# A change to a kernel

A Trainium2 kernel in Tile for eight cores. Each change is traced through the code before it is run; then its result is given, and at the end why.

## The inputs

From the reference program:

~~~python
D_MODEL = 1024
BATCH = 1
SEQ = 1024
DEPTH = 1
GRID_W = 64
N_HEADS_A = 8
HEAD_DIM = 64
W_ATTN = N_HEADS_A * HEAD_DIM
WIN_H = 8
WIN_W = 16
N_BLOCKS_B = 8
BLOCK_W = 64
W_LRU = N_BLOCKS_B * BLOCK_W
CONV_W = 4
C_LRU = 8.0
SPLITS = (W_ATTN, W_ATTN, W_ATTN, W_ATTN, W_LRU, W_LRU, D_MODEL, D_MODEL)
D_IN = sum(SPLITS)
ALPHA = (2 * DEPTH) ** 0.25
BETA = (8 * DEPTH) ** -0.25
LN_EPS = 1e-5
kernel_name = "hybrid_natten_rglru_deepnorm_encoder"
_drawn_inputs = setup_float32
def setup_float32(seed: int = 0) -> dict:
    key = jax.random.key(0)
    ks = jax.random.split(key, 16)
    f32 = jnp.float32
    D = D_MODEL
    x = jax.random.normal(ks[0], (BATCH, SEQ, D), f32)
    emb_ln_g = 1.0 + 0.01 * jax.random.normal(ks[1], (D,), f32)
    emb_ln_b = 0.01 * jax.random.normal(ks[2], (D,), f32)
    w_in = jax.random.normal(ks[3], (DEPTH, D, D_IN), f32) * D ** -0.5
    rpb = 0.1 * jax.random.normal(ks[4], (DEPTH, N_HEADS_A, 2 * WIN_H - 1, 2 * WIN_W - 1), f32)
    conv_w = jax.random.normal(ks[5], (DEPTH, CONV_W, W_LRU), f32) * CONV_W ** -0.5
    conv_b = 0.01 * jax.random.normal(ks[6], (DEPTH, W_LRU), f32)
    lru_gate_w = jax.random.normal(ks[7], (DEPTH, 2, 2, N_BLOCKS_B, BLOCK_W, BLOCK_W), f32) * BLOCK_W ** -0.5
    lru_gate_b = 0.01 * jax.random.normal(ks[8], (DEPTH, 2, 2, N_BLOCKS_B, BLOCK_W), f32)
    a_c = jax.random.uniform(ks[9], (DEPTH, 2, W_LRU), f32, 0.9, 0.999)
    a_base = a_c ** (1.0 / C_LRU)
    lru_lambda = jnp.log(a_base) - jnp.log1p(-a_base)
    w_branch_attn = jax.random.normal(ks[10], (DEPTH, W_ATTN, D), f32) * (W_ATTN ** -0.5) * BETA
    w_branch_lru = jax.random.normal(ks[11], (DEPTH, W_LRU, D), f32) * (W_LRU ** -0.5) * BETA
    b_merge = 0.01 * jax.random.normal(ks[12], (DEPTH, 2, D), f32)
    w_out = jax.random.normal(ks[13], (DEPTH, D, D), f32) * (D ** -0.5) * BETA
    ln_g = 1.0 + 0.01 * jax.random.normal(ks[14], (DEPTH, D), f32)
    ln_b = 0.01 * jax.random.normal(ks[15], (DEPTH, D), f32)
    return {"x": x, "emb_ln_g": emb_ln_g, "emb_ln_b": emb_ln_b, "w_in": w_in, "rpb": rpb,
            "conv_w": conv_w, "conv_b": conv_b, "lru_gate_w": lru_gate_w, "lru_gate_b": lru_gate_b,
            "lru_lambda": lru_lambda, "w_branch_attn": w_branch_attn, "w_branch_lru": w_branch_lru,
            "b_merge": b_merge, "w_out": w_out, "ln_g": ln_g, "ln_b": ln_b}
def setup_float32(seed=0):
    import zlib
    import numpy as np
    out = dict(_drawn_inputs(seed))
    spreads = {}
    factors = {'emb_ln_g': 5.257,
     'emb_ln_b': 4.091,
     'rpb': 8.0,
     'conv_b': 5.943,
     'lru_gate_b': 64.0,
     'w_branch_attn': 3.997,
     'b_merge': 35.963,
     'ln_g': 33.115,
     'ln_b': 32.956}
    for name, (base, spread) in spreads.items():
        noise = np.random.default_rng([zlib.crc32(name.encode()), seed]).standard_normal(out[name].shape)
        drawn = base * np.exp(spread * noise) if base else spread * noise
        out[name] = __import__('jax').numpy.asarray(drawn.astype(out[name].dtype))
    for name, factor in factors.items():
        out[name] = (out[name] * factor).astype(out[name].dtype)
    return out
def setup_inputs():
    return {k: jnp.asarray(v).astype(jnp.bfloat16) for k, v in setup_float32(0).items()}
~~~

## The kernel

This version passes the check below. Parts that the changes do not touch are left out, as marked.

~~~python
import contextlib
import math
import ml_dtypes
import numpy as np
import concourse.bass as bass
import concourse.tile as tile
from concourse import mybir
from concourse.replica_groups import get_cc_xor_peer_info
F32 = mybir.dt.float32
BF = mybir.dt.bfloat16
ACT = mybir.ActivationFunctionType
OP = mybir.AluOpType
AX = mybir.AxisListType
ALPHA = 2.0 ** 0.25
# ... lines 15 to 17 left out
GROUPS = [list(range(8))]
# ... lines 19 to 29 left out
    rs = np.clip(np.arange(rows) - 4, 0, 8)
    cs = np.clip(np.arange(cols) - 8, 0, 48)
    q = np.zeros((64, rows, cols), np.float32)
    k = np.zeros((64, rows, cols), np.float32)
    for a in range(9):
        q[a] = (rs == a)[:, None]
        kr = np.arange(rows)
        k[a] = np.where((kr >= a) & (kr < a + 8), 0.0, BIG)[:, None]
    for a in range(49):
        q[9 + a] = (cs == a)[None, :]
        kc = np.arange(cols)
        k[9 + a] = np.where((kc >= a) & (kc < a + 16), 0.0, BIG)[None, :]
    q = q.reshape(64, 2, 8, 4, 16)[:, :, ::-1, :, ::-1].transpose(0, 1, 3, 2, 4)
    return np.ascontiguousarray(q.reshape(64, 1024)).astype(ml_dtypes.bfloat16), k.reshape(64, 1024).astype(ml_dtypes.bfloat16)
def _route(arm, r, xor):
    p = get_cc_xor_peer_info(arm.logical, xor)
    return r ^ xor, p.peer_pid, p.peer_routing_id, p.peer_dma_mask
def _split_masks(routes):
    far = [i for i, t in enumerate(routes) if t[3] != 0xFFFF]
    near = [i for i, t in enumerate(routes) if t[3] == 0xFFFF]
    used = 0
    masks = [0] * len(routes)
    for i in far + near:
        n = 0
        for e in range(16):
            if n < 2 and (routes[i][3] >> e) & 1 and not (used >> e) & 1:
                masks[i] |= 1 << e
                used |= 1 << e
                n += 1
        assert n == 2
    return masks
def _ap(t, offset, dims):
    return bass.AP(t, offset, dims)
def kernel(tc, ins, outs):
    nc = tc.nc
    out = outs[0]
    x = ins["x"]
    w_in = ins["w_in"]
    ET = mybir.EngineType
    def hd(a):
        return a.tensor if isinstance(a, bass.AP) else a
    qm_np, km_np = _mask_tables()
    bf = ml_dtypes.bfloat16
    ident_d = nc.inline_tensor(np.eye(128).astype(bf), name="ident_c")
    qm_d = nc.inline_tensor(qm_np, name="qmask_c")
    km_d = nc.inline_tensor(km_np, name="kmask_c")
    sel = np.zeros((128, 2, 128), np.float32)
    sel[4:6, 0] = 1.0
    sel[0:2, 1] = 1.0
    sel_d = nc.inline_tensor(sel.reshape(128, 256).astype(bf), name="sel_c")
    pid = {}
    with contextlib.ExitStack() as es:
        cp = es.enter_context(tc.sbuf_pool(name="const", bufs=1))
        wk = es.enter_context(tc.sbuf_pool(name="work", bufs=2))
        wk4 = es.enter_context(tc.sbuf_pool(name="work4", bufs=4))
        pm = es.enter_context(tc.psum_pool(name="pmm", bufs=4))
# ... lines 86 to 92 stand in the diff
        wr = T("wr", [128, 3, 8, 128])
        BASES = [2560, 2048, 512, 1024, 0, 1536]
        ident2 = T("ident2", [128, 128])
        ident = ident2[:, :]
        vecs = T("vecs", [32, 128])
        selt = T("selt", [128, 2, 128])
        def xload(t0, n):
            nc.sync.dma_start(xall[:, t0:t0 + n, :], x[0, t0 * 128:(t0 + n) * 128, :].rearrange("(i p) f -> p i f", p=128))
        def wslice(j):
            nc.sync.dma_start(wr[:, j // 2, :, 64 * (j % 2):64 * (j % 2) + 64], w_in[0].rearrange("(k p) c -> p k c", p=128)[:, :, bass.ds(pid["sp"] * 64 + BASES[j], 64)])
        xo = T("xo", [128, 1024])
        PAD = 160
        rpad = dp.tile([1, PAD * 2 + 465], BF, name="rpad")
        rph = ins["rpb"][0, 0].rearrange("a b -> (a b)").unsqueeze(0)
        rt = rpad[:, :]
        pid["act"] = nc.scalar.partition_id()
        nc.scalar.dma_start(xo[:], x[0, bass.ds(pid["act"] * 128, 128), :])
        nc.sync.dma_start(ident2[:], ident_d[:, :])
# ... lines 111 to 118 stand in the diff
        for j in range(2, 4):
            wslice(j)
# ... lines 121 to 130 stand in the diff
        epsc = T("epsc", [128, 4], F32)
        for c, val in enumerate((EPS, EPS / (ALPHA * ALPHA), 1e-30, math.log(0.5))):
            nc.vector.memset(epsc[:, c:c + 1], val)
        u2 = T("u2", [128, 1027])
        nc.gpsimd.memset(u2[:, 0:2], 0.0)
        nc.gpsimd.memset(u2[:, 1024:1027], 0.0)
        gw = T("gw", [128, 2, 128])
        nc.gpsimd.memset(gw[:], 0.0)
        bz = T("bz", [128, 8, 2])
        cw = T("cw", [128, 4])
        for d in range(2):
            nc.gpsimd.dma_start(cw[64 * d:64 * d + 64], _ap(hd(ins["conv_w"]), 0, [[1, 64], [64, 4]]), allow_slow_non_contiguous=True)
        lam = T("lam", [128, 1])
        nc.gpsimd.dma_start(lam[:], ins["lru_lambda"][0].rearrange("a c -> (a c)").unsqueeze(1))
        cb = T("cb", [128, 1])
        nc.gpsimd.dma_start(cb[:], _ap(hd(ins["conv_b"]), 0, [[0, 2], [1, 64], [1, 1]]), allow_slow_non_contiguous=True)
        gb = T("gb", [128, 2])
        qT = T("qT", [128, 1024])
        kT = T("kT", [128, 1024])
        def warmup(n):
# ... lines 151 to 162 stand in the diff
            nc.vector.tensor_copy(vT[:], vps[:])
            nc.vector.tensor_scalar(hb[:], vps[:, 16:32], 0.5, None, OP.mult)
        wrow = T("wrow", [6, 3, 128])
# ... lines 166 to 172 stand in the diff
            nc.vector.scalar_tensor_tensor(wcol[:, c, 2:3], ps[:, 0:1], -1.0, wcol[:, c, 0:1], OP.mult, OP.subtract)
            nc.vector.tensor_copy(wcol[:, c, 3:4], ps[:, 1:2])
        def sums_t(c):
            pst = pt.tile([6, 128], BF, name="tr")
            nc.tensor.transpose(pst[:], wcol[:, c, :], ident)
            nc.vector.tensor_copy(wrow[:, c, :], pst[:])
        xT = T("xT", [128, 8, 1024])
        mvs = T("mvs", [128, 2], F32)
        rstd = T("rstd", [128, 1], F32)
        cols = T("cols", [128, 6])
        rowo = T("rowo", [6, 128])
        rows6 = T("rows6", [6, 1024])
        rsb = T("rsb", [128, 1024], F32)
        def stats_a():
            st = wk.tile([128, 2, 6], F32, name="st")
            for c in range(2):
                nc.vector.bn_stats(st[:, c, :], xo[:, c * 512:(c + 1) * 512])
            nc.vector.bn_aggr(mvs[:], st[:].rearrange("p a b -> p (a b)"))
            lv = wk.tile([128, 1], F32, name="lv")
            nc.scalar.activation(lv[:], mvs[:, 1:2], ACT.Ln, bias=epsc[:, 0:1])
            nc.scalar.activation(rstd[:], lv[:], ACT.Exp, scale=-0.5)
            nc.scalar.activation(cols[:, 3:4], lv[:], ACT.Exp, scale=0.5)
            nc.vector.tensor_copy(cols[:, 0:3:2], mvs[:, 0:1].broadcast_to([128, 2]))
            nc.vector.tensor_tensor(cols[:, 1:2], mvs[:, 0:1], cols[:, 0:1], OP.subtract)
# ... lines 197 to 203 stand in the diff
                (recv,) = cc.sems
                for arm in tc.SwitchCoreId([ET.Pool], n=128):
                    r = arm.logical % 8
                    routes = [_route(arm, r, xr) for xr in range(8)]
                    masks = _split_masks(routes)
                    cc.remote_dma_fused([
                        bass.RemoteDMATransfer(dma_engine_mask=m, src=rowo[:],
# ... lines 211 to 236 stand in the diff
            nc.tensor.matmul(ps[:], wrow[:, c, :], rows6[:, HS[hf]], start=False, stop=True)
        zb = T("zb", [64, 1024])
        szb = T("szb", [64, 1024])
# ... lines 240 to 255 stand in the diff
                src = _ap(ps.tensor, ps[64:128, c0:c0 + 1].offset, [pp, [cstep, 2], [64, 8], [1, 32]])
# ... lines 257 to 268 stand in the diff
            nc.scalar.activation(sza[64:128, sl], za[64:128, sl], ACT.Tanh, scale=0.5)
            nc.gpsimd.tensor_tensor(sza[64:128, sl], sza[64:128, sl], za[64:128, sl], OP.mult)
            nc.gpsimd.tensor_tensor(sza[64:128, sl], sza[64:128, sl], za[64:128, sl], OP.add)
        lsm = T("lsm", [128, 6], F32)
        gbh = T("gbh", [128, 2], F32)
        cbf = T("cbf", [128, 1], F32)
        dg = T("dg", [128, 2, 2, 64])
        def lru_consts_act():
            nc.scalar.activation(lsm[:, 0:1], lam[:], ACT.Abs)
            nc.scalar.activation(lsm[:, 1:2], lsm[:, 0:1], ACT.Exp, scale=-1.0)
            nc.scalar.activation(lsm[:, 2:3], lsm[:, 1:2], ACT.Ln, bias=1.0)
        def lru_consts():
            nc.vector.tensor_scalar(lsm[:, 3:4], lam[:], -1.0, 0.0, OP.mult, OP.max)
            nc.vector.tensor_tensor(lsm[:, 3:4], lsm[:, 3:4], lsm[:, 2:3], OP.add)
            nc.vector.tensor_scalar(lsm[:, 4:5], lsm[:, 3:4], -4.0, None, OP.mult)
            nc.vector.tensor_scalar(lsm[:, 5:6], lsm[:, 3:4], 4.0, None, OP.mult)
            nc.vector.tensor_scalar(gbh[:], gb[:], 0.5, None, OP.mult)
            nc.vector.tensor_copy(cbf[:], cb[:])
            for d in range(2):
                bc = [64, 2, 2, 64]
                nc.gpsimd.tensor_tensor(dg[64 * d:64 * d + 64], ident[64 * d:64 * d + 64, 64 * d:64 * d + 64].unsqueeze(1).unsqueeze(1).broadcast_to(bc),
                                        cw[64 * d:64 * d + 64, d:4:2].unsqueeze(2).unsqueeze(3).broadcast_to(bc), OP.mult)
        uc = T("uc", [128, 1024])
        tr_ = T("th_r", [128, 1024], F32)
        ti = T("th_i", [128, 1024], F32)
        la = T("la", [128, 1024], F32)
        lq = T("lq", [128, 1024], F32)
        lm = T("lm", [128, 1024], F32)
        hh = T("hh", [128, 1024])
        hl = T("hl", [128, 1], F32)
        def lru_conv(hf):
            ps = pm.tile([128, 512], F32, name="mm")
            for j in range(2):
                nc.tensor.matmul(ps[:], dg[:, j, :, :].rearrange("p a b -> p (a b)"), u2[:, hf * 512 + 2 * j:hf * 512 + 2 * j + 512], start=(j == 0), stop=(j == 1))
            nc.vector.tensor_scalar(uc[0:64, HS[hf]], ps[0:64, :], cbf[0:64, :], None, OP.add)
            nc.scalar.activation(uc[64:128, HS[1 - hf]], ps[64:128, ::-1], ACT.Identity, bias=cbf[64:128, :])
        def lru_gate(c, g, dst):
            ps = pm.tile([128, 512], F32, name="mm")
            nc.tensor.matmul(ps[:], gw[:, g, :], uc[:, HS[c]], start=True, stop=True)
            nc.scalar.activation(dst[:, HS[c]], ps[:], ACT.Tanh, scale=0.5, bias=gbh[:, g:g + 1])
        def lru_b(c):
            sl = HS[c]
            nc.scalar.activation(la[:, sl], tr_[:, sl], ACT.Exp, scale=lsm[:, 4:5], bias=lsm[:, 4:5])
            nc.scalar.activation(lq[:, sl], tr_[:, sl], ACT.Tanh, scale=lsm[:, 5:6], bias=lsm[:, 5:6])
            nc.gpsimd.tensor_tensor(lm[:, sl], la[:, sl], la[:, sl], OP.mult)
        def lru_i(c):
            sl = HS[c]
            nc.vector.scalar_tensor_tensor(ti[:, sl], ti[:, sl], 1.0, uc[:, sl], OP.add, OP.mult)
        def lru_m(c):
            sl = HS[c]
            nc.vector.scalar_tensor_tensor(lm[:, sl], lm[:, sl], 1.0, lq[:, sl], OP.add, OP.mult)
        def lru_sq(c):
# ... lines 321 to 331 stand in the diff
                nc.vector.tensor_copy(hl[:], hh[:, 511:512])
        yt = T("yt", [128, 1024])
        def lru_y(hf):
            sl = HS[hf]
# ... lines 336 to 342 stand in the diff
        ub = dp.tile([3, 16, 23 * 32], BF, name="ub")
        def late_small_loads():
            q = nc.gpsimd
            for d in range(2):
                q.dma_start(gb[64 * d:64 * d + 64], _ap(hd(ins["lru_gate_b"]), 128 * d, [[1, 64], [64, 2]]), allow_slow_non_contiguous=True)
# ... lines 348 to 354 stand in the diff
            ut = ub[:, :, :]
# ... lines 356 to 375 stand in the diff
            q.dma_start(lngb[:, 0, :], _ap(hd(ins["ln_g"]), 0, [[0, 128], [1, 1024]]))
            q.dma_start(lngb[:, 1, :], _ap(hd(ins["ln_b"]), 0, [[0, 128], [1, 1024]]))
        va = T("va", [128, 4, 4, 64])
        k3 = kT[:, :].rearrange("p (r c) -> p r c", c=64)
        z3 = sza[:, :].rearrange("p (r c) -> p r c", c=64)
        y3 = yt[:, :].rearrange("p (r c) -> p r c", c=64)
        def v_tr():
            vps2 = pt.tile([128, 4, 4, 64], BF, name="tr")
            for rc in range(4):
                for g in range(4):
                    nc.tensor.transpose(vps2[:, rc, g, :], vTt[64:128, g, 4 * rc:4 * rc + 4, :].rearrange("p r c -> p (r c)"), ident[64:128, 64:128])
            nc.vector.tensor_copy(va[:], vps2[:])
        def att_s(R, g):
            ps = pm.tile([128, 384], F32, name="mm")
            qs = slice(R * 512 + g * 128, R * 512 + g * 128 + 128)
            nc.tensor.matmul(ps[:], qT[:, qs], k3[:, 4 * R:4 * R + 12, K0[g]:K0[g] + 32], start=True, stop=False)
            nc.tensor.matmul(ps[:], ident, bias[:, R * 3 + KIND[g], :], start=False, stop=True)
            mx = wk4.tile([128, 1], F32, name="mx")
            nc.vector.tensor_reduce(mx[:], ps[:], AX.X, OP.max, negate=True)
            p = wk4.tile([128, 384], BF, name="p")
            sm = wk4.tile([128, 1], F32, name="sm")
            nc.scalar.activation(p[:], ps[:], ACT.Exp, bias=mx[:], accum_out=sm[:])
            return p, sm
        def att_n(pair):
            p, sm = pair
            rv = wk4.tile([128, 1], F32, name="rv")
# ... lines 402 to 413 stand in the diff
                nc.tensor.matmul(po[64:128, g, :], va[:, R + c, g, :], pT[:, c, :], start=(c == 0), stop=(c == 2), tile_position=(0, 64))
# ... lines 415 to 446 stand in the diff
        def gate_act(b4):
# ... lines 448 to 455 stand in the diff
            for arm in tc.SwitchCoreId([ET.Pool], n=128):
                r = arm.logical % 8
                routes = [_route(arm, r, xr) for xr in range(8)]
                masks = _split_masks(routes)
                cc.remote_dma_fused([
                    bass.RemoteDMATransfer(dma_engine_mask=m, src=src[p0:p0 + 64, d * 128:(d + 1) * 128],
                                           dst=bass.Dst(dst_t[64 * (r % 2):64 * (r % 2) + 64, r // 2, :], rid=rid, pnc=pnc, write_sem=sem.sem))
                    for (d, pnc, rid, _), m in zip(routes, masks) if d in ranks])
        bps = {}
        def branch_b(hb2):
            pb = pm.tile([128, 4, 128], F32, name="mm")
            for m in range(4):
                mc = hb2 * 4 + m
                for j in range(4):
                    nc.tensor.matmul(pb[:, m, :], wb[:, j, mc * 128:(mc + 1) * 128], ybr[:, j, :], start=(j == 0), stop=(j == 3))
# ... lines 471 to 477 stand in the diff
            pa = pm.tile([128, 4, 128], F32, name="mm")
            for m in range(4):
                mc = hb2 * 4 + m
# ... lines 481 to 598 stand in the diff
        branch_a(0)
        branch_a(1)
        fin = T("fin", [128, 1024])
        st2 = T("st2", [128, 3, 6], F32)
        parts = [(0, 512), (512, 768), (768, 1024)]
        pos = [pm.tile([128, c1 - c0], F32, name="mm") for c0, c1 in parts]
        for kh in range(2):
            for pi, (c0, c1) in enumerate(parts):
                if kh == 0:
                    for kc in range(c0 // 128, c1 // 128):
                        nc.tensor.matmul(pos[pi][:, kc * 128 - c0:kc * 128 - c0 + 128], ho[:, kc, :], ident, start=(kc * 128 == c0), stop=False, skip_group_check=True)
                for k in range(4 * kh, 4 * kh + 4):
                    nc.tensor.matmul(pos[pi][:], mT[:, k, :], wo[:, k, c0:c1], start=False, stop=(k == 7), skip_group_check=True)
        for pi in range(3):
            nc.vector.bn_stats(st2[:, pi, :], pos[pi][:])
        mv2 = T("mv2", [128, 2], F32)
        nc.vector.bn_aggr(mv2[:], st2[:].rearrange("p a b -> p (a b)"))
        rs2 = T("rs2", [128, 1], F32)
        nmr = T("nmr", [128, 1], F32)
        tn = T("tn", [128, 512], F32)
        t1b = T("t1b", [128, 512])
        nc.scalar.activation(rs2[:], mv2[:, 1:2], ACT.Ln, bias=epsc[:, 1:2])
        nc.scalar.activation(rs2[:], rs2[:], ACT.Exp, scale=-0.5)
        nc.vector.scalar_tensor_tensor(tn[:], pos[0][:], mv2[:, 0:1], lngb[:, 0, HS[0]], OP.subtract, OP.mult)
        nc.vector.scalar_tensor_tensor(nmr[:], mv2[:, 0:1], -1.0, rs2[:], OP.mult, OP.mult)
        nc.vector.scalar_tensor_tensor(fin[:, HS[0]], tn[:], rs2[:], lngb[:, 1, HS[0]], OP.mult, OP.add)
        for pi in (1, 2):
            nc.scalar.activation(t1b[:, 256 * (pi - 1):256 * pi], pos[pi][:], ACT.Identity, scale=rs2[:], bias=nmr[:])
        nc.vector.tensor_tensor(t1b[:], t1b[:], lngb[:, 0, HS[1]], OP.mult)
        nc.vector.tensor_tensor(fin[:, HS[1]], t1b[:], lngb[:, 1, HS[1]], OP.add)
        ga = xall
        with tc.collective(replica_groups=GROUPS, shared_outs=[ga[:]], sems=4) as cc:
            for arm in tc.SwitchCoreId([mybir.EngineType.Pool], n=128):
                r = arm.logical % 8
                if r == 0:
                    cc.wait_entry_barrier(synchronizes=[ga[:]])
                    for n in range(2):
                        cc.wait_inc(cc.sems[2 * n], 3 * 16, acquire=[ga[:, 1:4, HS[n]]])
                        cc.wait_inc(cc.sems[2 * n + 1], 4 * 8, acquire=[ga[:, 4:8, HS[n]]])
                else:
                    _, pnc, rid, mask = _route(arm, r, r)
                    for n in range(2):
                        cc.remote_dma(ga[:, r, HS[n]], fin[:, HS[n]], remote_sem=cc.sems[2 * n + (r >= 4)], pid=pnc, routing_id=rid, dma_engine_mask=mask)
        o3 = out[0].rearrange("(r p) f -> p r f", p=128)
        for arm in tc.SwitchCoreId([mybir.EngineType.SP], n=128):
            if arm.logical % 8 == 0:
                for n in range(2):
                    nc.sync.dma_start(o3[:, 0, HS[n]], fin[:, HS[n]])
                    nc.sync.dma_start(o3[:, 1:4, HS[n]], ga[:, 1:4, HS[n]])
                    nc.sync.dma_start(o3[:, 4:8, HS[n]], ga[:, 4:8, HS[n]])
~~~

## The check

Each version is built for the chip and then run in the instruction-level simulator with its race detector on. The run must end, and the outputs must be finite and agree with the reference within bounds. A version can fail by a data race, a semaphore race, a deadlock, NaN or inf, wrong values, a read of memory that it has not written, or a refusal by the build. The simulator fills memory that was never written with NaN and refuses most reads of bytes that still belong to an earlier tile. Tile gives a tile its slot at its first write; tiles of one tag take their slots in the order in which the code first writes them, while other ready work may be reordered; a deadlock over slots is found when the kernel is built.

## Change 1, to the kernel above

~~~diff
--- before.py
+++ after.py
@@ -86,7 +86,7 @@
         pt = es.enter_context(tc.psum_pool(name="ptr", bufs=3))
         pv = es.enter_context(tc.psum_pool(name="ppv", bufs=1))
         dp = es.enter_context(tc.tile_pool(name="dram", bufs=1, space=bass.MemoryType.DRAM))
-        es.enter_context(tc.manual_schedule(engines={ET.PE, ET.Activation, ET.SP}))
+        es.enter_context(tc.manual_schedule(engines={ET.PE, ET.Activation, ET.SP, ET.DVE}))
         def T(name, shape, dt=BF):
             return cp.tile(shape, dt, name=name)
         xall = T("xall", [128, 8, 1024])
@@ -111,8 +111,8 @@
         xload(0, 2)
         nc.sync.dma_start(vecs[0:8, :], ins["emb_ln_g"][:].rearrange("(k p) -> k p", p=128))
         nc.sync.dma_start(vecs[8:16, :], ins["emb_ln_b"][:].rearrange("(k p) -> k p", p=128))
+        nc.sync.dma_start(vecs[16:32, :], ins["b_merge"][0].rearrange("t (k p) -> (t k) p", p=128))
         xload(2, 2)
-        nc.sync.dma_start(vecs[16:32, :], ins["b_merge"][0].rearrange("t (k p) -> (t k) p", p=128))
         pid["sp"] = nc.sync.partition_id()
         for j in range(2):
             wslice(j)
@@ -121,10 +121,10 @@
         nc.sync.dma_start(selt[:], sel_d[:, :].rearrange("p (a b) -> p a b", a=2))
         for t in (4, 6):
             xload(t, 2)
-        nc.sync.dma_start(rpad[:, PAD:PAD + 465], rph)
-        nc.sync.dma_start(_ap(rt.tensor, rt.offset, [[PAD + 465, 2], [1, PAD]]), _ap(rph.tensor, rph.offset, [[0, 2], [1, PAD]]))
         for j in range(4, 6):
             wslice(j)
+        nc.sync.dma_start(rpad[:, PAD:PAD + 465], rph)
+        nc.sync.dma_start(_ap(rt.tensor, rt.offset + 0, [[PAD + 465, 2], [1, PAD]]), _ap(rph.tensor, rph.offset, [[0, 2], [1, PAD]]))
         nc.scalar.preload_act_table_set("natural_log_exp_and_others")
         warm = T("warm", [128, 512])
         nc.vector.memset(warm[:], 0.0)
@@ -151,12 +151,12 @@
             ps = pm.tile([128, 512], F32, name="mm")
             for _ in range(n):
                 nc.tensor.matmul(ps[:], warm[:, 0:128], warm[:], start=True, stop=True)
-        warmup(12)
+        warmup(10)
         vT = T("vT", [128, 32], F32)
         vB = T("vB", [128, 16])
         hb = T("hb", [128, 16], F32)
         def vec_prep():
-            vps = pt.tile([128, 32], BF, name="tr")
+            vps = pm.tile([128, 32], BF, name="mm")
             nc.tensor.transpose(vps[:], vecs[:], ident[0:32, 0:32])
             nc.vector.tensor_copy(vB[:], vps[:, 0:16])
             nc.vector.tensor_copy(bz[:], vps[:, 0:16].rearrange("p (a k) -> p k a", a=2))
@@ -166,7 +166,7 @@
         wcol = T("wcol", [128, 3, 6])
         nc.gpsimd.memset(wcol[:], 0.0)
         def sums(c):
-            ps = pm.tile([128, 2], F32, name="mm")
+            ps = pt.tile([128, 2], F32, name="tr")
             for k in range(8):
                 nc.tensor.matmul(ps[:], wr[:, c, k, :], bz[:, k, :], start=(k == 0), stop=(k == 7))
             nc.vector.tensor_scalar(wcol[:, c, 0:2], ps[:, 0:1].broadcast_to([128, 2]), -1.0, None, OP.mult)
@@ -197,7 +197,9 @@
         def stats_b():
             nc.vector.tensor_copy(cols[:, 4:5], rstd[:])
             nc.vector.tensor_tensor(cols[:, 5:6], rstd[:], cols[:, 4:5], OP.subtract)
-            ps = pt.tile([6, 128], BF, name="tr")
+            nc.vector.scalar_tensor_tensor(mvs[:, 1:2], mvs[:, 0:1], -1.0, rstd[:], OP.mult, OP.mult)
+        def stats_send():
+            ps = pm.tile([6, 128], BF, name="mm")
             nc.tensor.transpose(ps[:], cols[:], ident)
             nc.vector.tensor_copy(rowo[:], ps[:])
             with tc.collective(replica_groups=GROUPS, shared_outs=[rows6[:]], sems=1) as cc:
@@ -211,26 +213,40 @@
                                                dst=bass.Dst(rows6[:, r * 128:(r + 1) * 128], rid=rid, pnc=pnc, write_sem=recv.sem))
                         for (dst, pnc, rid, _), m in zip(routes, masks)])
                 cc.wait_inc(recv, 16, acquire=[rows6[:]])
+        ho = T("ho", [128, 8, 128])
+        xn = T("xn", [128, 1024])
+        def own_norm():
+            nc.vector.tensor_scalar(xn[:], xo[:], rstd[:], mvs[:, 1:2], OP.mult, OP.add)
+        def own_tr():
+            tp = pm.tile([128, 8, 128], BF, name="mm")
+            for k in range(8):
+                nc.tensor.transpose(tp[:, k, :], xn[:, k * 128:(k + 1) * 128], ident)
+            return tp
+        def own_ev(tp, ks):
+            for k in ks:
+                nc.scalar.activation(ho[:, k, :], tp[:, k, :], ACT.Identity, scale=vT[:, k:k + 1], bias=vT[:, 8 + k:9 + k])
         def row_bc(hf):
             pb = pm.tile([128, 512], F32, name="mm")
             nc.tensor.matmul(pb[:], selt[0:6, 0, :], rows6[:, HS[hf]], start=True, stop=True)
             nc.scalar.activation(rsb[:, HS[hf]], pb[:], ACT.Copy)
         HS = [slice(0, 512), slice(512, 1024)]
-        def trans(hf, kk):
-            tr = pt.tile([128, 2, 512], BF, name="tr")
-            for k2 in range(2):
-                for i in range(4):
-                    k = 2 * kk + k2
-                    nc.tensor.transpose(tr[:, k2, i * 128:(i + 1) * 128], xall[:, 4 * hf + i, k * 128:(k + 1) * 128], ident)
+        def tr_tiles():
+            return [pt.tile([128, 2, 512], BF, name="tr") for _ in range(3)] + [pv.tile([128, 2, 512], BF, name="pv")]
+        def tr_mm(trs, hf, kk, pr):
             for k2 in range(2):
                 k = 2 * kk + k2
-                if k2 == 0:
-                    nc.scalar.activation(xT[:, k, HS[hf]], tr[:, k2, :], ACT.Copy, scale=vT[:, k:k + 1])
-                else:
-                    nc.vector.tensor_scalar(xT[:, k, HS[hf]], tr[:, k2, :], vT[:, k:k + 1], None, OP.mult)
-        def proj(hf, c):
-            ps = pm.tile([128, 512], F32, name="mm")
-            for k in range(8):
+                for i in (2 * pr, 2 * pr + 1):
+                    nc.tensor.transpose(trs[kk][:, k2, i * 128:(i + 1) * 128], xall[:, 4 * hf + i, k * 128:(k + 1) * 128], ident)
+        def tr_ev(trs, hf, k, act):
+            tr = trs[k // 2]
+            if act:
+                nc.scalar.activation(xT[:, k, HS[hf]], tr[:, k % 2, :], ACT.Copy, scale=vT[:, k:k + 1])
+            else:
+                nc.vector.tensor_scalar(xT[:, k, HS[hf]], tr[:, k % 2, :], vT[:, k:k + 1], None, OP.mult)
+        def proj(hf, c, ps=None, ks=range(8)):
+            if ps is None:
+                ps = pm.tile([128, 512], F32, name="mm")
+            for k in ks:
                 nc.tensor.matmul(ps[:], wr[:, c, k, :], xT[:, k, HS[hf]], start=(k == 0), stop=False)
             return ps
         def proj_end(ps, hf, c):
@@ -240,16 +256,20 @@
         za = T("za", [128, 1024])
         sza = T("sza", [128, 1024])
         vTt = T("vTt", [128, 4, 16, 32])
-        def ev_u(ps, hf):
+        def ev_u2(ps, hf):
             sl = HS[hf]
             nc.vector.tensor_tensor(u2[0:64, 2 + hf * 512:2 + hf * 512 + 512], ps[64:128, :], rsb[64:128, sl], OP.mult)
             nc.scalar.activation(u2[64:128, 1 + hf * 512:1 + hf * 512 + 512], u2[0:64, 2 + hf * 512:2 + hf * 512 + 512], ACT.Copy)
+        def ev_zb(ps, hf):
+            sl = HS[hf]
             nc.vector.tensor_tensor(zb[:, sl], ps[0:64, :], rsb[0:64, sl], OP.mult)
             nc.scalar.activation(szb[:, sl], zb[:, sl], ACT.Tanh, scale=0.5)
-            nc.vector.scalar_tensor_tensor(szb[:, sl], szb[:, sl], 1.0, zb[:, sl], OP.add, OP.mult)
-        def ev_kv(ps, hf):
+            nc.gpsimd.tensor_tensor(szb[:, sl], szb[:, sl], zb[:, sl], OP.mult)
+            nc.gpsimd.tensor_tensor(szb[:, sl], szb[:, sl], zb[:, sl], OP.add)
+        def ev_k(ps, hf):
             sl = HS[hf]
             nc.vector.scalar_tensor_tensor(kT[0:64, sl], ps[0:64, :], 0.125, rsb[0:64, sl], OP.mult, OP.mult)
+        def ev_v(ps, hf):
             pp = list(ps[64:128, 0:1].ap[0])
             rp = list(rsb[64:128, 0:1].ap[0])
             for g0, gs, c0, cstep in ((0, 3, 0, 32), (1, 1, 8, 16)):
@@ -257,12 +277,14 @@
                 rsv = _ap(rsb.tensor, rsb[64:128, hf * 512 + c0:hf * 512 + c0 + 1].offset, [rp, [cstep, 2], [64, 8], [1, 32]])
                 dst = (vTt[64:128, 0:4:3, :, :] if gs == 3 else vTt[64:128, 1:3, :, :])[:, :, 8 * hf:8 * hf + 8, :]
                 nc.vector.tensor_tensor(dst, src, rsv, OP.mult)
-        def ev_qz(ps, hf):
+        def ev_q(ps, hf):
             sl = HS[hf]
             src = ps[0:64, :].rearrange("p (r g c) -> p r g c", g=4, c=16)[:, ::-1, :, ::-1]
             rsv = rsb[0:64, sl].rearrange("p (r g c) -> p r g c", g=4, c=16)[:, ::-1, :, ::-1]
             dst = qT[0:64, sl].rearrange("p (g r c) -> p r g c", g=4, c=16)
             nc.vector.tensor_tensor(dst, src, rsv, OP.mult)
+        def ev_za(ps, hf):
+            sl = HS[hf]
             nc.vector.tensor_tensor(za[64:128, sl], ps[64:128, :], rsb[64:128, sl], OP.mult)
         def silu_a(hf):
             sl = HS[hf]
@@ -321,11 +343,13 @@
             sl = HS[c]
             nc.scalar.activation(lm[:, sl], lm[:, sl], ACT.Ln, bias=epsc[:, 2:3])
             nc.scalar.activation(lm[:, sl], lm[:, sl], ACT.Exp, scale=0.5, bias=epsc[:, 3:4])
+        def lru_x(c):
+            sl = HS[c]
+            if c == 0:
+                nc.gpsimd.memset(lm[:, 0:1], 0.5)
+            nc.gpsimd.tensor_tensor(ti[:, sl], ti[:, sl], lm[:, sl], OP.mult)
         def lru_scan(c):
             sl = HS[c]
-            if c == 0:
-                nc.vector.memset(lm[:, 0:1], 0.5)
-            nc.vector.tensor_tensor(ti[:, sl], ti[:, sl], lm[:, sl], OP.mult)
             init = 0.0 if c == 0 else hl[:, 0:1]
             nc.vector.tensor_tensor_scan(hh[:, sl], la[:, sl], ti[:, sl], init, OP.mult, OP.add)
             if c == 0:
@@ -336,7 +360,7 @@
             ps = pm.tile([64, 512], F32, name="mm")
             nc.tensor.matmul(ps[:], ident[:, 0:64], hh[:, sl], start=True, stop=False)
             nc.tensor.matmul(ps[:], ident[:, 64:128], hh[:, HS[1 - hf]][:, ::-1], start=False, stop=True)
-            nc.vector.scalar_tensor_tensor(yt[0:64, sl], ps[:], 0.5, szb[:, sl], OP.mult, OP.mult)
+            nc.vector.scalar_tensor_tensor(yt[0:64, sl], ps[:], 0.25 / ALPHA, szb[:, sl], OP.mult, OP.mult)
         K0 = [0, 8, 24, 32]
         KIND = [0, 1, 1, 2]
         bias = T("bias", [128, 6, 384])
@@ -348,7 +372,12 @@
             for d in range(2):
                 q.dma_start(gw[64 * d:64 * d + 64, :, 64 * d:64 * d + 64],
                             ins["lru_gate_w"][0, d, :, 0].rearrange("g d e -> d g e"))
-        def bias_loads():
+        wg = T("wg", [128, 8, 2048])
+        wb = T("wb", [128, 4, 1024])
+        wa = T("wa", [128, 4, 1024])
+        wo = T("wo", [128, 8, 1024])
+        lngb = T("lngb", [128, 2, 1024])
+        def bulk_loads():
             q = nc.sync
             q.dma_start(qT[64:128, :], qm_d[:, :])
             q.dma_start(kT[64:128, :], km_d[:, :])
@@ -356,20 +385,16 @@
             for s in range(3):
                 q.dma_start(ub[s].rearrange("p (r j) -> p r j", j=32),
                             _ap(rt.tensor, rt.offset + PAD - 4 * 31 - 8 * s, [[1, 16], [31, 23], [1, 32]]))
+            def wgl(c):
+                q.dma_start(wg[:, :, c * 512:(c + 1) * 512],
+                            w_in[0].rearrange("(k p) c -> p k c", p=128)[:, :, 3072 + c * 512:3072 + (c + 1) * 512])
+            wgl(0)
             for R in range(2):
                 for s in range(3):
                     q.dma_start(bias[:, R * 3 + s, :],
                                 _ap(ut.tensor, ut.offset + s * 16 * 736 + (4 - 4 * R) * 32, [[32, 8], [736, 16], [1, 384]]))
-        wg = T("wg", [128, 8, 2048])
-        wb = T("wb", [128, 4, 1024])
-        wa = T("wa", [128, 4, 1024])
-        wo = T("wo", [128, 8, 1024])
-        lngb = T("lngb", [128, 2, 1024])
-        def bulk_loads():
-            q = nc.sync
-            for c in range(4):
-                q.dma_start(wg[:, :, c * 512:(c + 1) * 512],
-                            w_in[0].rearrange("(k p) c -> p k c", p=128)[:, :, 3072 + c * 512:3072 + (c + 1) * 512])
+            for c in range(1, 4):
+                wgl(c)
             q.dma_start(wb[:], ins["w_branch_lru"][0].rearrange("(j p) n -> p j n", p=128))
             q.dma_start(wa[:], ins["w_branch_attn"][0].rearrange("(j p) n -> p j n", p=128))
             q.dma_start(wo[:], ins["w_out"][0].rearrange("(k p) n -> p k n", p=128))
@@ -402,12 +427,15 @@
             nc.vector.reciprocal(rv[:], sm[:])
             nc.vector.tensor_scalar(p[:], p[:], rv[:], None, OP.mult)
             return p
-        def att_t(R, g, p):
+        def att_t(R, g, p, act=False):
             tp = pt.tile([128, 3, 128], BF, name="tr")
             for c in range(3):
                 nc.tensor.transpose(tp[:, c, :], p[:, c * 128:(c + 1) * 128], ident)
             pT = wk.tile([128, 3, 128], BF, name="pT")
-            nc.vector.tensor_copy(pT[:], tp[:])
+            if act:
+                nc.scalar.activation(pT[:], tp[:], ACT.Copy)
+            else:
+                nc.vector.tensor_copy(pT[:], tp[:])
             return pT
         def att_v(R, g, pT, po):
             for c in range(3):
@@ -415,32 +443,13 @@
         def att_out(R, po):
             for g in range(4):
                 nc.vector.scalar_tensor_tensor(y3[64:128, 8 * R:8 * R + 8, 16 * g:16 * g + 16],
-                                               po[64:128, g, ::-1].rearrange("p (r c) -> p r c", c=16), 0.5,
+                                               po[64:128, g, ::-1].rearrange("p (r c) -> p r c", c=16), 0.25 / ALPHA,
                                                z3[64:128, 8 * R:8 * R + 8, 16 * g:16 * g + 16], OP.mult, OP.mult)
-        ho = T("ho", [128, 8, 128])
-        hof = T("hof", [128, 8, 128], F32)
-        mub = T("mub", [128, 128], F32)
-        rso = T("rso", [128, 128], F32)
         sg = T("sg", [128, 16, 128])
-        def own_rows():
-            po_ = pm.tile([128, 2, 128], F32, name="mm")
-            pid["pe"] = nc.tensor.partition_id()
-            pid["pool"] = nc.gpsimd.partition_id()
-            own = rows6[:, bass.ds(pid["pe"] * 128, 128)]
-            nc.tensor.matmul(po_[:, 0, :], selt[0:6, 1, :], own, start=True, stop=True)
-            nc.tensor.matmul(po_[:, 1, :], selt[0:6, 0, :], own, start=True, stop=True)
-            nc.scalar.activation(mub[:], po_[:, 0, :], ACT.Copy)
-            nc.scalar.activation(rso[:], po_[:, 1, :], ACT.Copy)
-            bc = [128, 8, 128]
-            gq = nc.gpsimd
-            gq.tensor_tensor(hof[:], mub[:].unsqueeze(1).broadcast_to(bc), vT[:, 0:8].unsqueeze(2).broadcast_to(bc), OP.mult)
-            gq.tensor_tensor(hof[:], xT[:, :, bass.ds(pid["pool"] * 128, 128)], hof[:], OP.subtract)
-            gq.tensor_tensor(hof[:], hof[:], rso[:].unsqueeze(1).broadcast_to(bc), OP.mult)
-            gq.tensor_tensor(ho[:], hof[:], vT[:, 8:16].unsqueeze(2).broadcast_to(bc), OP.add)
         gps = {}
         def gate_mm(mc):
             if mc % 4 == 0:
-                gps[mc // 4] = pm.tile([128, 4, 128], F32, name="mm")
+                gps[mc // 4] = pt.tile([128, 4, 128], F32, name="tr") if mc // 4 == 2 else pm.tile([128, 4, 128], F32, name="mm")
             ps = gps[mc // 4]
             for k in range(8):
                 nc.tensor.matmul(ps[:, mc % 4, :], wg[:, k, mc * 128:(mc + 1) * 128], ho[:, k, :], start=(k == 0), stop=(k == 7))
@@ -448,8 +457,6 @@
             for m in range(4):
                 mc = b4 * 4 + m
                 nc.scalar.activation(sg[:, mc, :], gps[b4][:, m, :], ACT.Tanh, scale=0.5, bias=hb[:, mc:mc + 1])
-            hs = 0.5 / ALPHA
-            nc.vector.tensor_scalar(sg[:, b4 * 4:b4 * 4 + 4, :], sg[:, b4 * 4:b4 * 4 + 4, :], hs, hs, OP.mult, OP.add)
         ybr = T("ybr", [128, 4, 128])
         yar = T("yar", [128, 4, 128])
         def send(cc, src, p0, dst_t, ranks, sem):
@@ -471,7 +478,7 @@
             bps[hb2] = pb
         def branch_m(hb2):
             t2 = cp.tile([128, 4, 128], F32, name=f"t2_{hb2}")
-            nc.vector.tensor_tensor(t2[:], bps[hb2][:], sg[:, 8 + hb2 * 4:12 + hb2 * 4, :], OP.mult)
+            nc.vector.scalar_tensor_tensor(t2[:], sg[:, 8 + hb2 * 4:12 + hb2 * 4, :], 1.0, bps[hb2][:], OP.add, OP.mult)
             bps[hb2] = t2
         mT = T("mT", [128, 8, 128])
         def branch_a(hb2):
@@ -481,118 +488,136 @@
                 for j in range(4):
                     nc.tensor.matmul(pa[:, m, :], wa[:, j, mc * 128:(mc + 1) * 128], yar[:, j, :], start=(j == 0), stop=(j == 3))
             t1 = wk.tile([128, 4, 128], F32, name="t1")
-            nc.vector.tensor_tensor(t1[:], pa[:], sg[:, hb2 * 4:hb2 * 4 + 4, :], OP.mult)
+            nc.vector.scalar_tensor_tensor(t1[:], sg[:, hb2 * 4:hb2 * 4 + 4, :], 1.0, pa[:], OP.add, OP.mult)
             nc.vector.tensor_tensor(mT[:, hb2 * 4:hb2 * 4 + 4, :], t1[:], bps[hb2][:], OP.add)
-        dve_order = tc.manual_schedule(engines={ET.DVE})
-        dve_order.__enter__()
+        trs = tr_tiles()
+        for kk in range(4):
+            tr_mm(trs, 0, kk, 0)
         stats_a()
         vec_prep()
         warmup(3)
         stats_b()
+        for kk in range(2):
+            tr_mm(trs, 0, kk, 1)
+        stats_send()
+        for kk in range(2, 4):
+            tr_mm(trs, 0, kk, 1)
         late_small_loads()
-        bias_loads()
         bulk_loads()
-        for kk in range(4):
-            trans(0, kk)
+        for k in range(8):
+            tr_ev(trs, 0, k, k % 2 == 0)
+        own_norm()
         lru_consts_act()
         nc.scalar.preload_act_table_set("exp_and_others")
+        pz0 = proj(0, 0)
+        op_ = own_tr()
+        own_ev(op_, range(8))
         sums(0)
-        pz0 = proj(0, 0)
+        pk0 = proj(0, 1)
+        sums(1)
+        lru_consts()
         sums_t(0)
-        sums(1)
-        pk0 = proj(0, 1)
+        trs = tr_tiles()
+        for kk in range(4):
+            tr_mm(trs, 1, kk, 0)
         sums_t(1)
         row_bc(0)
+        for kk in range(4):
+            tr_mm(trs, 1, kk, 1)
+            for k in (2 * kk, 2 * kk + 1):
+                tr_ev(trs, 1, k, k in (0, 2, 4))
+        row_bc(1)
         proj_end(pz0, 0, 0)
-        lru_consts()
-        ev_u(pz0, 0)
         proj_end(pk0, 0, 1)
-        dve_order.__exit__(None, None, None)
-        for kk in range(4):
-            trans(1, kk)
-        row_bc(1)
-        ev_kv(pk0, 0)
+        ev_u2(pz0, 0)
         pz1 = proj(1, 0)
         proj_end(pz1, 1, 0)
-        ev_u(pz1, 1)
-        own_rows()
         sums(2)
+        ev_u2(pz1, 1)
+        ev_zb(pz0, 0)
+        ev_zb(pz1, 1)
         pq0 = proj(0, 2)
         sums_t(2)
         proj_end(pq0, 0, 2)
+        ev_k(pk0, 0)
         lru_conv(0)
         lru_conv(1)
-        ev_qz(pq0, 0)
+        ev_v(pk0, 0)
         pk1 = proj(1, 1)
+        proj_end(pk1, 1, 1)
+        ev_q(pq0, 0)
+        ev_za(pq0, 0)
         lru_gate(0, 0, tr_)
         lru_gate(0, 1, ti)
-        proj_end(pk1, 1, 1)
+        ev_k(pk1, 1)
+        ev_v(pk1, 1)
+        pq1 = proj(1, 2, None, range(4))
         lru_gate(1, 0, tr_)
         lru_gate(1, 1, ti)
-        ev_kv(pk1, 1)
+        proj(1, 2, pq1, range(4, 8))
+        proj_end(pq1, 1, 2)
+        lru_i(0)
         lru_b(0)
+        tiles = [(R, g) for R in range(2) for g in range(4)]
+        ps_, pts, pns = {}, {}, {}
+        ps_[0] = att_s(*tiles[0])
+        ev_q(pq1, 1)
+        v_tr()
+        ps_[1] = att_s(*tiles[1])
         lru_b(1)
+        ev_za(pq1, 1)
         silu_a(0)
-        pq1 = proj(1, 2)
-        proj_end(pq1, 1, 2)
-        ev_qz(pq1, 1)
-        v_tr()
-        tiles = [(R, g) for R in range(2) for g in range(4)]
-        ps_, pts = {}, {}
-        ps_[0] = att_s(*tiles[0])
-        gate_mm(0)
-        gate_mm(1)
-        ps_[1] = att_s(*tiles[1])
-        gate_mm(2)
-        gate_mm(3)
-        ps_[2] = att_s(*tiles[2])
         silu_a(1)
-        gate_act(0)
-        lru_i(0)
-        lru_i(1)
-        lru_m(0)
-        lru_m(1)
-        nc.scalar.preload_act_table_set("natural_log_exp_and_others")
-        lru_sq(0)
+        pns[0] = att_n(ps_[0])
         pos_ = [pv.tile([128, 4, 128], F32, name="pv"), None]
         with tc.collective(replica_groups=GROUPS, shared_outs=[ybr[:], yar[:]], sems=2) as cc:
             sb_, sa_ = cc.sems
-            gsch = {0: [4], 1: [5], 2: [6], 3: [7], 4: [8, 9], 5: [10, 11], 6: [], 7: []}
             for i in range(8):
-                gl = list(gsch[i])
-                pn = att_n(ps_[i])
-                pts[i] = att_t(*tiles[i], pn)
-                if i + 3 < 8:
-                    ps_[i + 3] = att_s(*tiles[i + 3])
+                pts[i] = att_t(*tiles[i], pns[i], act=(i >= 5))
+                if i + 2 < 8:
+                    ps_[i + 2] = att_s(*tiles[i + 2])
+                if i + 1 < 8:
+                    pns[i + 1] = att_n(ps_[i + 1])
                 if i == 0:
+                    lru_i(1)
+                    lru_m(0)
+                    lru_m(1)
+                    nc.scalar.preload_act_table_set("natural_log_exp_and_others")
+                elif i == 1:
+                    lru_sq(0)
+                elif i == 2:
                     lru_sq(1)
+                    lru_x(0)
+                elif i == 3:
+                    nc.scalar.preload_act_table_set("exp_and_others")
                     lru_scan(0)
+                    lru_x(1)
+                elif i == 4:
+                    att_out(0, pos_[0])
+                    send(cc, yt, 64, yar, range(0, 4), sa_)
+                    pos_[1] = pv.tile([128, 4, 128], F32, name="pv")
                     lru_scan(1)
-                if i == 1:
-                    nc.scalar.preload_act_table_set("exp_and_others")
-                for mc in gl:
-                    gate_mm(mc)
-                att_v(*tiles[i], pts[i], pos_[tiles[i][0]])
-                if i == 3:
+                    gate_act(0)
+                elif i == 5:
+                    gate_act(1)
+                elif i == 6:
                     lru_y(0)
                     lru_y(1)
                     send(cc, yt, 0, ybr, range(8), sb_)
                     cc.wait_inc(sb_, 16, acquire=[ybr[:]])
-                    att_out(0, pos_[0])
-                    send(cc, yt, 64, yar, range(0, 4), sa_)
-                    pos_[1] = pv.tile([128, 4, 128], F32, name="pv")
-                if i in (3, 5):
-                    gate_act({3: 1, 5: 2}[i])
-                if i == 6:
-                    branch_b(0)
-                if i == 7:
-                    branch_b(1)
+                    gate_act(2)
+                for mc in range(2 * i, 2 * i + 2):
+                    if mc < 12:
+                        gate_mm(mc)
+                att_v(*tiles[i], pts[i], pos_[tiles[i][0]])
             att_out(1, pos_[1])
             send(cc, yt, 64, yar, range(4, 8), sa_)
             cc.wait_inc(sa_, 16, acquire=[yar[:]])
             for mc in range(12, 16):
                 gate_mm(mc)
             gate_act(3)
+            branch_b(0)
+            branch_b(1)
             branch_m(0)
             branch_m(1)
         nc.scalar.preload_act_table_set("natural_log_exp_and_others")
~~~

### Trace

1. The diff, in order.
   - `manual_schedule` gains `ET.DVE`, so PE, Activation, SP and DVE all keep written order. The inner `dve_order` block goes.
   - SP loads: the `b_merge`, `rpad` and `wslice(4..5)` loads change places. `+ 0` changes nothing.
   - `warmup(12)` becomes 10; `vec_prep` moves from tag `tr` to `mm`.
   - `sums` moves from `mm` to `tr`.
   - `stats_b` is split: `mvs[:, 1:2]` is overwritten, and `stats_send` uses `mm`.
   - New `own_norm`, `own_tr`, `own_ev` write `xn` and `ho`; `own_rows` goes.
   - `trans` becomes `tr_tiles` (three `tr`, one `pv`), `tr_mm` and `tr_ev`; `proj` takes a partial k range.
   - Evacuations are split; the end of the silu for `szb` goes to Pool; `lru_x` goes to Pool.
   - Factors become 0.25/ALPHA with `sg + 1`; bulk loads are merged; `att_t` gets an ACT path; `gps[2]` uses `tr`.
   - The driver order is rewritten.

2. PSUM budget. `pm` has 4 slots (`mm`), `ptr` has 3 (`tr`), `ppv` has 1 (`pv`): eight banks, which the Trainium skill's PSUM page gives as the whole of a partition. A `[128, 2, 512]` BF tile is 2048 bytes, one bank. The space is legal; any extra live tile must wait for a slot.

3. Early values. `nc.vector.scalar_tensor_tensor(mvs[:, 1:2], mvs[:, 0:1], -1.0, rstd[:], OP.mult, OP.mult)` gives -mean*rstd. The old variance was read by the `Ln` of `stats_a`, which produces `rstd`, so the overwrite comes after it by dependency. `own_norm` then computes xo*rstd - mean*rstd. `own_ev` scales by `vT[:, k]` and adds `vT[:, 8 + k]`, which are gain and bias in the `vecs` row order. `ho` is fully written for k = 0..7 before `gate_mm`. Closed.

4. Is the scaling preserved? Before: y*0.5 times (sg*0.5/ALPHA + 0.5/ALPHA). After: y*0.25/ALPHA times (sg + 1). The product is the same, on both branches. `szb*zb + zb` equals `(szb + 1)*zb`. The new Pool operands (`szb`, `zb`, `ti`, `lm`) are all SBUF, so the ban on Pool in PSUM is not touched.

5. Slots of `tr` and `pv`, first batch. `trs = tr_tiles()` and `tr_mm(trs, 0, kk, 0)` for kk 0..3 first-write A0, A1, A2 in `tr` and A3 in `pv`. `vec_prep` and `stats_send`, which fall between the two halves, now use `mm`, so they ask for no `tr` slot. The second halves follow, then `tr_ev` for k = 0..7 reads every tile. Nothing between first write and release needs a fourth `tr`. Closes.

6. Next `tr` users in PE order. `sums(0)` takes a slot after A0 is evacuated, `sums(1)` another, `sums_t(0)` the third. Their readers on DVE are the `wcol` writes and `nc.vector.tensor_copy(wrow[:, c, :], pst[:])`; in DVE order these are sums(0), sums(1), `lru_consts`, sums_t(0). `lru_consts` reads `lsm` from ACT's `lru_consts_act`, issued before `own_ev`, so no PE dependency loops back. All three slots come free.

7. Second batch. `trs = tr_tiles()`, then
   `for kk in range(4): tr_mm(trs, 1, kk, 0)`
   first-writes B0, B1, B2 into the three `tr` slots and B3 into `pv`. The next PE work in written order is `sums_t(1)`, whose printed body is unchanged: `pst = pt.tile([6, 128], BF, name="tr")` and `nc.tensor.transpose(pst[:], wcol[:, c, :], ident)`. Does a slot exist for it?

8. Who would release B0? Its readers are `tr_ev(trs, 1, 0, ...)` and `tr_ev(trs, 1, 1, ...)`, which read `tr[:, k % 2, :]` over all 512 columns. Columns 256..511 are written only by `tr_mm(trs, 1, 0, 1)` (pr = 1, i = 2, 3). That call stands after `sums_t(1)` and after `row_bc(0)`:
   `sums_t(1)`
   `row_bc(0)`
   `for kk in range(4): tr_mm(trs, 1, kk, 1)`
   The same holds for B1 (kk = 1) and B2 (kk = 2). B3 is in `pv` and frees nothing for `tr`.

9. Can the order bend? PE is in the manual set before and after the change, so the pr = 1 transposes cannot pass the `sums_t(1)` transpose. `pst` is first written after B0..B2, so it cannot take a slot ahead of them either. Is the tag really shared? If the `name` did not group tiles, the many `pt.tile(..., name="tr")` and `pm.tile(..., name="mm")` tiles would exceed eight banks; the shared name is what the three slots serve. So the cycle is: the `pst` transpose waits for release of a B tile; release waits for `tr_ev`; `tr_ev` waits for `tr_mm(.., 1)`; that waits behind the `pst` transpose on PE. No engine speed changes this.

10. `mm` slots. Around the projections `pz0`, `op_`, `pk0` and `row_bc(0)` are four, and `op_` is freed by `own_ev`. `pz0` ends at `ev_zb(pz0, 0)` before `pq0` opens. `pk0`, `pq0` and two conv tiles fill four; `pk1` waits for a conv evacuation that precedes it on DVE and ACT. No second cycle there.

11. Attention loop. At i = 0, `att_s(2)` follows `att_t(0)`, and gate tile 0 opens. At i = 2, `ps_[3]`, `ps_[4]`, gate 0 and gate 1 make four, and scores release through the exponential written in `att_s`. At i = 4 `gate_act(0)` frees gate 0, and gate 2 takes one `tr` slot, leaving two for `att_t`. At i = 6 `gate_act(2)` follows all of mc 8..11. `pos_[0]` takes `pv` after B3 is read; `pos_[1]` is first written at i = 4, after `att_out(0, ...)`. No further cycle.

12. Weighing. The arithmetic and the Pool moves hold. The fault is the fourth `tr` tile wanted while three half-filled transpose tiles hold all slots under a fixed PE order. It is certain on every schedule, and would be found at build as a deadlock over slots. Forecast: deadlock at `sums_t(1)`.

Verdict before the run: it deadlocks (chance of passing: 4 in 100).

### Result

The version deadlocked.

~~~text
concourse.bass_interp.DeadlockException: Deadlock detected!
Tile tr_547 (needed by I-548, InstMatmult from kernel.py::177) is waiting for a slot of tag 'tr' (without tag= or offset=, a tile's tag is its name) of pool 'ptr' (bufs=3); all of that tag's slots are held by tr_527, tr_528, tr_529.
If the tiles on a line above must be live at the same time, raise bufs= for their tag or give some of them another tag.
Core 0, ins I-549, InstTensorCopy from kernel.py::178 deadlocked waiting for instruction I-548, InstMatmult from kernel.py::177 to complete in instruction I-549
Core 0, ins I-551, InstMatmult from kernel.py::230 deadlocked waiting for instruction I-548, InstMatmult from kernel.py::177 to start in instruction I-551
Core 0, ins I-552, InstActivation from kernel.py::231 deadlocked waiting for instruction I-551, InstMatmult from kernel.py::230 to complete in instruction I-552
Core 0, ins I-553, InstMatmult from kernel.py::239 deadlocked waiting for instruction I-551, InstMatmult from kernel.py::230 to start in instruction I-553
Core 0, ins I-554, InstMatmult from kernel.py::239 deadlocked waiting for instruction I-553, InstMatmult from kernel.py::239 to start in instruction I-554
Core 0, ins I-555, InstMatmult from kernel.py::239 deadlocked waiting for instruction I-554, InstMatmult from kernel.py::239 to start in instruction I-555
Core 0, ins I-556, InstMatmult from kernel.py::239 deadlocked waiting for instruction I-553, InstMatmult from concourse/kernel
~~~

## Trying a fix

Steps 7 to 9 found this fault: tr_547 is the pst tile of sums_t(1), wanted by the transpose I-548, and tr_527, tr_528 and tr_529 are B0, B1 and B2. I-551 and I-553 are row_bc(0) and the first second-half transpose, queued behind it.

~~~diff
--- before.py
+++ after.py
@@ -518,8 +518,8 @@
         lru_consts()
         sums_t(0)
+        sums_t(1)
         trs = tr_tiles()
         for kk in range(4):
             tr_mm(trs, 1, kk, 0)
-        sums_t(1)
         row_bc(0)
         for kk in range(4):
~~~

Ahead of the second batch, sums_t(1) takes the slot of sums(0), freed by DVE writes already in order. The copies of both sums_t calls precede every tr_ev of that batch, so B0 to B2 obtain their slots, and no tr tile is requested between their halves. Values stay the same, and wrow[:, 1, :] is ready sooner. The four mm slots also recount without a cycle. The remaining risk is a hidden fault later in the rewritten order. Chance of passing: 85 in 100.

The patched version passed the check.

The run confirms that the new order removes the circular wait and that no later fault stops the check; the patched version was not run on a chip. The patch cures the fault. It gives up the placing of `sums_t(1)` between the two halves of the second batch of transposes, which three `tr` slots do not allow. By the code, just before `proj_end(pk0, 0, 1)` would also do, a place not tried.

## Why change 1 failed

The rule comes from the code and the check's description: in this kernel a tag has as many slots as its pool's `bufs`, and an engine in `manual_schedule` keeps written order, so a PE instruction whose tile waits for a slot holds back all later PE work, and the wait never ends if every release depends on that work. Before the change each `trans` call wrote all the transposes and the evacuations of its `tr` tile together, with no first write of another tile of that tag between them in the code.

On a chip. The build stops while the instructions are being ordered, so no program exists and nothing reaches a chip.

The trace in hindsight. Steps 7 to 9 decided the case, and the run of the changed version bore them out.

Step 10 counts `pz0`, `op_`, `pk0` and the `row_bc(0)` tile, which are four as it says. It leaves out the tile of `row_bc(1)`, but `own_ev(op_, range(8))` stands before both `row_bc` calls on ACT and frees the slot of `op_`, so the omission changes nothing.

The patched version keeps the later order and passed, so the absence of a further deadlock that steps 10 and 11 argue for holds there. No step named a second fault.

To carry over. When a change splits the filling of PSUM tiles into two passes under a fixed PE order, count the slots of their tag and check that each other tile of that tag first written between the passes has a slot that is free, or that comes free without the second pass.
